# A change to a kernel

A Trainium2 kernel in Tile for eight cores. Each change is traced through the code before it is run; then its result is given, and at the end why.

## The inputs

From the reference program:

~~~python
D_MODEL = 1024
BATCH = 1
SEQ = 2048
DEPTH = 1
SB_HEAD_DIM = 64
SB_WIDTH = D_MODEL // 2
SB_HEADS = SB_WIDTH // SB_HEAD_DIM
GLA_HEADS = 4
GLA_WIDTH = D_MODEL - SB_WIDTH
GLA_DV = GLA_WIDTH // GLA_HEADS
GLA_DK = GLA_DV // 2
GLA_KEY_WIDTH = GLA_HEADS * GLA_DK
GLA_GATE_RANK = 16
GLA_GATE_NORMALIZER = 16.0
GLA_CHUNK = 64
Q_BLOCK = 128
D_FF = 2816
CONV_WIDTH = 3
EPS = 1e-6
IN_SPLITS = (SB_WIDTH, SB_WIDTH, SB_WIDTH,
             GLA_KEY_WIDTH, GLA_KEY_WIDTH, GLA_WIDTH,
             GLA_GATE_RANK, GLA_WIDTH)
IN_COLS = sum(IN_SPLITS)
kernel_name = "hybrid_stickbreak_gla_convffn"
_drawn_inputs = setup_float32
def setup_float32(seed: int = 0) -> dict:
    key = jax.random.key(0)
    ks = jax.random.split(key, 16)
    nrm = lambda k, shape, s: jax.random.normal(k, shape, dtype=jnp.float32) * s
    gain = lambda k, shape: 1.0 + 0.02 * jax.random.normal(k, shape, dtype=jnp.float32)
    return {
        "x": nrm(ks[0], (BATCH, SEQ, D_MODEL), 1.0),
        "attn_norm_g": gain(ks[1], (DEPTH, D_MODEL)),
        "w_in": nrm(ks[2], (DEPTH, D_MODEL, IN_COLS), D_MODEL ** -0.5),
        "w_gate_up": nrm(ks[3], (DEPTH, GLA_GATE_RANK, GLA_KEY_WIDTH), GLA_GATE_RANK ** -0.5),
        "b_gate_up": nrm(ks[4], (DEPTH, GLA_KEY_WIDTH), 0.1),
        "sb_out_g": gain(ks[5], (DEPTH, SB_WIDTH)),
        "gla_out_g": gain(ks[6], (DEPTH, GLA_WIDTH)),
        "w_out": nrm(ks[7], (DEPTH, D_MODEL, D_MODEL), D_MODEL ** -0.5),
        "ffn_norm_g": gain(ks[8], (DEPTH, D_MODEL)),
        "w_ffn_up": nrm(ks[9], (DEPTH, D_MODEL, 2 * D_FF), D_MODEL ** -0.5),
        "conv_w": nrm(ks[10], (DEPTH, CONV_WIDTH, 2 * D_FF), CONV_WIDTH ** -0.5),
        "conv_b": nrm(ks[11], (DEPTH, 2 * D_FF), 0.01),
        "w_ffn_down": nrm(ks[12], (DEPTH, D_FF, D_MODEL), D_FF ** -0.5),
        "final_norm_g": gain(ks[13], (D_MODEL,)),
    }
def setup_float32(seed=0):
    import zlib
    import numpy as np
    out = dict(_drawn_inputs(seed))
    spreads = {}
    factors = {'b_gate_up': 3.629,
     'sb_out_g': 4.625,
     'gla_out_g': 7.774,
     'ffn_norm_g': 4.874,
     'conv_b': 8.0,
     'final_norm_g': 2.743}
    for name, (base, spread) in spreads.items():
        noise = np.random.default_rng([zlib.crc32(name.encode()), seed]).standard_normal(out[name].shape)
        drawn = base * np.exp(spread * noise) if base else spread * noise
        out[name] = __import__('jax').numpy.asarray(drawn.astype(out[name].dtype))
    for name, factor in factors.items():
        out[name] = (out[name] * factor).astype(out[name].dtype)
    return out
def setup_inputs():
    return {k: jnp.asarray(v).astype(jnp.bfloat16) for k, v in setup_float32(0).items()}
~~~

## The kernel

This version passes the check below. Parts that the changes do not touch are left out, as marked.

~~~python
import numpy as np
import ml_dtypes
import concourse.bass as bass
from concourse import mybir
F32 = mybir.dt.float32
BF16 = mybir.dt.bfloat16
F16 = mybir.dt.float16
ALU = mybir.AluOpType
ACT = mybir.ActivationFunctionType
S = 2048
D = 1024
FF = 2816
# ... lines 13 to 16 left out
ECLAMP = 1e19
TW = 264
# ... lines 19 to 21 left out
def _consts(nc):
    ident = np.eye(128, dtype=np.float32)
    u = np.arange(128)[:, None]
    s = np.arange(128)[None, :]
    strict = (u < s).astype(np.float32)
    gla = ((u <= s) & (u // 64 == s // 64)).astype(np.float32)
    lo = np.zeros((128, 128), np.float32)
    lo[:64, :] = 1.0
    ones = np.ones((128, 128), np.float32)
    gla4 = np.tile(gla, (1, 4))
    scan = np.tile((np.arange(512) % 64 != 0).astype(np.float32)[None, :], (128, 1))
    cb = np.concatenate([ident, strict, lo, ones, gla4, scan], 1).astype(ml_dtypes.bfloat16)
    tri = (u >= s).astype(np.float32)
    ch = np.concatenate([tri, ones], 1).astype(np.float16)
    sel = np.zeros((8, 22, 8), np.float32)
    for r in range(8):
        for j in range(2):
            if r > 0:
                sel[r, 2 * r + j, j] = 1.0
            for c in range(1, 4):
                sel[r, 14 + 2 * c + j, 2 * c + j] = 1.0
    sel = sel.astype(ml_dtypes.bfloat16)
    return (
        nc.inline_tensor(cb, name="cst_bf"),
        nc.inline_tensor(ch, name="cst_h"),
        nc.inline_tensor(sel, name="cst_sel"),
    )
def kernel(tc, ins, outs):
    nc = tc.nc
    x = ins["x"]
    out = outs[0]
    pid = nc.partition_id()
    hh = pid // 2
    cb_d, ch_d, sel_d = _consts(nc)
    pers = tc.alloc_tile_pool(name="pers", bufs=1)
    p2 = tc.alloc_tile_pool(name="p2", bufs=1)
    p1 = tc.alloc_tile_pool(name="p1", bufs=1, side="right")
    ps = tc.alloc_tile_pool(name="ps", bufs=1, space=bass.MemoryType.PSUM)
    nc.scalar.preload_act_table_set("natural_log_exp_and_others")
    cb = pers.tile([128, 1536], BF16, name="cb")
    xn = pers.tile([128, 2, D], BF16, name="xn")
    def xload(c, eng):
        eng.dma_start(
            out=xn[(c % 2) * 64:(c % 2) * 64 + 64, c // 2, :],
            in_=x[0, bass.ds(pid * 64 + c * 512, 64), :],
        )
    stg0 = p1.tile([8, 128], BF16, name="stg0")
    xload(0, nc.sync)
    xload(1, nc.scalar)
    nc.sync.dma_start(out=cb[:, 0:128], in_=cb_d[:, 0:128])
    nc.scalar.dma_start(out=stg0[:], in_=ins["attn_norm_g"][0, :].rearrange("(r p) -> r p", p=128))
    xload(2, nc.sync)
    xload(3, nc.scalar)
    ident = cb[:, 0:128]
    m_strict = cb[:, 128:256]
    ones_lo = cb[:, 256:384]
    ones_b = cb[:, 384:512]
    m_gla4 = cb[:, 512:1024]
    m_scan = cb[:, 1024:1536]
    ch = pers.tile([128, 256], F16, name="ch")
    tri_h = ch[:, 0:128]
    ones_h = ch[:, 128:256]
    w1 = p1.tile([128, 8, 512], BF16, name="w1")
    wlr = p1.tile([128, 8, 16], BF16, name="wlr")
    wg = p1.tile([16, 64], BF16, name="wg")
    w_in = ins["w_in"]
    def wcol(dst, off, n, eng):
        eng.dma_start(out=dst, in_=w_in[0, :, bass.ds(off, n)].rearrange("(k p) c -> p k c", p=128))
    wcol(w1[:, :, 0:64], pid * 64, 64, nc.sync)
    wcol(w1[:, :, 64:128], pid * 64 + 512, 64, nc.sync)
    wcol(w1[:, :, 384:448], pid * 64 + 1024, 64, nc.sync)
    wcol(w1[:, :, 448:512], pid * 64 + 2048, 64, nc.sync)
    nc.sync.dma_start(out=wlr[:], in_=w_in[0, :, 2560:2576].rearrange("(k p) c -> p k c", p=128))
    nc.sync.dma_start(out=wg[:], in_=ins["w_gate_up"][0, :, bass.ds(hh * 64, 64)])
    wcol(w1[:, :, 320:384], pid * 64 + 2576, 64, nc.sync)
    wcol(w1[:, :, 128:192], hh * 64 + 1536, 64, nc.sync)
    wcol(w1[:, :, 192:256], hh * 64 + 1792, 64, nc.sync)
    nc.sync.dma_start(out=ch[:], in_=ch_d[:, :])
    nc.sync.dma_start(out=cb[:, 128:1536], in_=cb_d[:, 128:1536])
    bgb = pers.tile([128, 1], BF16, name="bgb")
    gout = pers.tile([128, 1], BF16, name="gout")
    nc.sync.dma_start(out=bgb[0:64, :], in_=ins["b_gate_up"][0, bass.ds(hh * 64, 64)].rearrange("(p o) -> p o", o=1))
    nc.sync.dma_start(out=gout[0:64, :], in_=ins["sb_out_g"][0, bass.ds(pid * 64, 64)].rearrange("(p o) -> p o", o=1))
# ... lines 105 to 114 stand in the diff
    for t in range(2):
        sq = p1.tile([128, D], BF16, name="sqx", tag="sqx", bufs=1)
        ssq = p1.tile([128, 1], F32, name="ssqx", tag="ssqx", bufs=2)
        nc.scalar.activation(sq[:], xn[:, t, :], ACT.Square, accum_out=ssq[:])
        rs = p1.tile([128, 1], F32, name="rsx", tag="rsx", bufs=2)
        nc.scalar.activation(rs[:], ssq[:], ACT.Ln, scale=1.0 / D, bias=epst[:])
        nc.scalar.activation(rs[:], rs[:], ACT.Exp, scale=-0.5)
        if t == 0:
            pt = psum([128, 8], BF16, "mm", 2)
            nc.tensor.transpose(pt[:], stg0[:], ident[0:8, 0:8])
            nc.vector.tensor_copy(g1[:], pt[:])
        xs = p1.tile([128, D], BF16, name="xs", tag="xs", bufs=2)
        nc.vector.tensor_scalar(xs[:], xn[:, t, :], rs[:], None, ALU.mult)
        pT = psum([128, 8, 128], BF16, "z", 2)
        for k in range(8):
            nc.tensor.transpose(pT[:, k, :], xs[:, k * 128:(k + 1) * 128], ident)
        for c2 in range(2):
            nc.vector.tensor_tensor(
                hown[:, 2 * t + c2, :, :].rearrange("p t k -> p k t"),
                pT[:, :, c2 * 64:c2 * 64 + 64],
                g1[:].unsqueeze(2).to_broadcast([128, 8, 64]),
                ALU.mult,
            )
    def bcast(pairs, **kw):
        with tc.collective(replica_groups=GROUPS, shared_outs=[d for d, _ in pairs], sems=len(pairs)) as cc:
            incs = [
                cc.remote_dma_broadcast_einops(d, sr, remote_sem=sm, **kw)
                for (d, sr), sm in zip(pairs, cc.sems)
            ]
            for (d, _), sm, inc in zip(pairs, cc.sems, incs):
                cc.wait_inc(sm, inc, acquire=[d])
    bcast(
        [
            (hT[:, c].rearrange("p r t k -> p r (t k)"), hown[:, c].rearrange("p t k -> p (t k)"))
            for c in range(4)
        ],
        repeat="R p f -> S p R f",
    )
    bgf = pers.tile([128, 1], F32, name="bgf")
    nc.vector.tensor_scalar(bgf[0:64, :], bgb[0:64, :], -1.0, None, ALU.mult)
    nc.vector.memset(bgf[64:128, :], 0.0)
# ... lines 156 to 161 stand in the diff
    Pv = p2.tile([64, 32, 2, 64], BF16, name="Pv")
    dec = p2.tile([64, 32], F32, name="dec")
# ... lines 164 to 170 stand in the diff
    nc.gpsimd.memset(kn2[0:64, :, 1, :], 0.0)
    rcv_g = pers.tile([128, 8, TW], BF16, name="rcv_g")
    oT = pers.tile([128, 8, TW], BF16, name="oT")
# ... lines 174 to 180 stand in the diff
    def up_load(dst, i0, n, k, eng):
        return eng.dma_start(
            out=dst[:, k, :, :],
            in_=w_up[0, k * 128:(k + 1) * 128, :].rearrange("p (h c) -> p h c", h=2)[:, :, i0 * 128:(i0 + n) * 128],
        )
    gate_inst = None
    late = []
    stgA = p2.tile([88, 128], BF16, name="stgA")
    stgB = p2.tile([96, 128], BF16, name="stgB")
    nc.sync.dma_start(out=stgA[:], in_=ins["conv_w"][0, 0:2, :].rearrange("t (r p) -> (t r) p", p=128))
    nc.sync.dma_start(out=stgB[0:44, :], in_=ins["conv_w"][0, 2, :].rearrange("(r p) -> r p", p=128))
    nc.sync.dma_start(out=stgB[44:88, :], in_=ins["conv_b"][0, :].rearrange("(r p) -> r p", p=128))
    nc.sync.dma_start(out=stgB[88:96, :], in_=ins["ffn_norm_g"][0, :].rearrange("(r p) -> r p", p=128))
    cw = pers.tile([128, 184], F32, name="cw")
    xh = pers.tile([22, D], BF16, name="xh")
    nc.vector.memset(xh[0:2, :], 0.0)
    for r in range(1, 8):
        nc.scalar.dma_start(out=xh[2 * r:2 * r + 2, :], in_=x[0, r * 64 - 2:r * 64, :])
    for c in range(1, 4):
        nc.scalar.dma_start(out=xh[14 + 2 * c:16 + 2 * c, :], in_=x[0, bass.ds(pid * 64 + (c * 512 - 2), 2), :])
# ... lines 201 to 234 stand in the diff
                c = c0
# ... lines 236 to 371 stand in the diff
            for a in range(2):
                n = 8 * c + 2 * t + a
# ... lines 374 to 469 stand in the diff
        p3 = tc.alloc_tile_pool(name="p3", bufs=1, side="right")
        wuB = p3.tile([128, 8, 2, (NI - NA) * 128], BF16, name="wuB")
# ... lines 472 to 502 stand in the diff
            mybir.DependencyInfo(mybir.DependencyClass.Sync, mybir.DependencyReason.DATA), reason="late weights",
        )
    exchange([3], False)
    p2.release()
    p4 = tc.alloc_tile_pool(name="p4", bufs=1)
    actT = p4.tile([128, NI, 256], BF16, name="actT")
    early = p4.tile([128, NE, 2, 192], BF16, name="early")
    def ffn_up(i, c0, n, tags, hold=False):
        nt = n * 66
        cols = slice(c0 * 66, c0 * 66 + nt)
        wt, ii = (wuA, i) if i < NA else (wuB, i - NA)
        res = []
        for hx in range(2):
            f = hx * NI + i
            p = psum([128, 512], F32, tags[(2 * i + hx) % len(tags)], 2)
            for k in range(8):
                nc.tensor.matmul(
                    p[:, 0:nt], wt[:, k, hx, ii * 128:(ii + 1) * 128], x1g[:, k, cols], start=(k == 0), stop=(k == 7)
                )
            pv = p[:, 0:nt].rearrange("p (c t) -> p c t", t=66)
            cv = p4.tile([128, 4, 64], F32, name="cv", tag="cv", bufs=3)
            nc.scalar.activation(
                cv[:, 0:n, :], pv[:, :, 2:66], ACT.Identity, bias=cw[:, 132 + f:133 + f], scale=cw[:, 88 + f:89 + f]
            )
            nc.vector.scalar_tensor_tensor(
                cv[:, 0:n, :], pv[:, :, 1:65], cw[:, 44 + f:45 + f], cv[:, 0:n, :], ALU.mult, ALU.add
            )
            if hold:
                c2 = early[:, i, hx, :].rearrange("p (c t) -> p c t", t=64)
            elif hx == 0:
                c2 = p4.tile([128, 4, 64], F32, name="c2", tag="c2", bufs=2)
            else:
                c2 = p4.tile([128, 4, 64], BF16, name="c3", tag="c3", bufs=3)
            nc.vector.scalar_tensor_tensor(
                c2[:, 0:n, :], pv[:, :, 0:64], cw[:, f:f + 1], cv[:, 0:n, :], ALU.mult, ALU.add
            )
            res.append(c2)
        if hold:
            return
        sl = p4.tile([128, 4, 64], BF16, name="sl", tag="sl", bufs=3)
        nc.scalar.activation(sl[:, 0:n, :], res[0][:, 0:n, :], ACT.Silu)
        nc.vector.tensor_tensor(
# ... lines 545 to 553 stand in the diff
    x1c = p4.tile([128, 8, 256], BF16, name="x1c")
    for m in range(8):
        nc.gpsimd.tensor_copy(
            x1c[:, m, :].rearrange("p (c t) -> p c t", t=64),
            x1[:, m, :].rearrange("p (c t) -> p c t", t=66)[:, :, 2:66],
        )
    wd = p4.tile([128, NI, D], BF16, name="wd")
    for q in range(2):
        nc.sync.dma_start(
            out=wd[:, q * 11:(q + 1) * 11, :],
            in_=ins["w_ffn_down"][0, q * 1408:(q + 1) * 1408, :].rearrange("(i p) d -> p i d", p=128),
        )
# ... lines 566 to 574 stand in the diff
    nhalf = p4.tile([128, 1], F32, name="nhalf")
    nc.vector.memset(nhalf[:], -0.5)
    for t in range(2):
        sqj = p4.tile([128, 512], BF16, name="sqj", tag="sqj", bufs=1)
        s2 = p4.tile([128, 2], F32, name="s2", tag="s2", bufs=2)
        pp = []
        for n2 in range(2):
            p = psum([128, 512], F32, "z" if n2 == 0 else "L", 2)
            pp.append(p)
            for m in range(4):
                nc.tensor.matmul(
                    p[:, m * 128:(m + 1) * 128],
                    x1c[:, 4 * n2 + m, t * 128:(t + 1) * 128],
                    ident,
                    start=(m == 0), stop=False, skip_group_check=True,
                )
            for i in range(NI):
                nc.tensor.matmul(
                    p[:], actT[:, i, t * 128:(t + 1) * 128], wd[:, i, n2 * 512:(n2 + 1) * 512],
                    start=False, stop=(i == NI - 1), skip_group_check=True,
                )
            nc.scalar.activation(sqj[:], p[:], ACT.Square, accum_out=s2[:, n2:n2 + 1])
        rr = p4.tile([128, 1], F32, name="rr", tag="rr", bufs=2)
        nc.vector.tensor_tensor(rr[:], s2[:, 0:1], s2[:, 1:2], ALU.add)
        nc.vector.tensor_scalar(rr[:], rr[:], 1.0 / D, EPS, ALU.mult, ALU.add)
        nc.gpsimd.tensor_tensor(rr[:], rr[:], nhalf[:], ALU.pow)
        for n2 in range(2):
            nc.vector.scalar_tensor_tensor(
                yb[:, t, n2 * 512:(n2 + 1) * 512], pp[n2][:], rr[:], gfin[:, n2 * 512:(n2 + 1) * 512], ALU.mult, ALU.mult
            )
        every = p5.tile([128, 8, D], BF16, name="every", tag="every", bufs=2)
        bcast([(every[:], yb[:, t, :])], repeat="R p f -> S p R f")
        for c2 in range(2):
            (nc.sync if c2 == 0 else nc.scalar).dma_start(
                out=out[0, :, :].rearrange("(c r t) d -> c t r d", r=8, t=64)[2 * t + c2],
                in_=every[c2 * 64:(c2 + 1) * 64, :, :],
            )
    ps.release()
    p4.release()
    p5.release()
    pers.release()
~~~

## The check

Each version is built for the chip and then run in the instruction-level simulator with its race detector on. The run must end, and the outputs must be finite and agree with the reference within bounds. A version can fail by a data race, a semaphore race, a deadlock, NaN or inf, wrong values, a read of memory that it has not written, or a refusal by the build. The simulator fills memory that was never written with NaN and refuses most reads of bytes that still belong to an earlier tile. Tile gives a tile its slot at its first write; tiles of one tag take their slots in the order in which the code first writes them, while other ready work may be reordered; a deadlock over slots is found when the kernel is built.

## Change 1, to the kernel above

~~~diff
--- before.py
+++ after.py
@@ -105,10 +105,11 @@
     nc.sync.dma_start(out=gout[64:128, :], in_=ins["gla_out_g"][0, bass.ds(pid * 64, 64)].rearrange("(p o) -> p o", o=1))
     epst = pers.tile([128, 1], F32, name="epst")
     nc.vector.memset(epst[:], EPS)
-    wm = p1.tile([128, 512], BF16, name="wm")
+    wm = p1.tile([128, 256], BF16, name="wm")
     nc.vector.memset(wm[:], 0.5)
+    banks = {"mm": 1, "my": 1, "g": 1, "O": 1, "z": 2, "L": 2}
     def psum(shape, dt, tag, bufs):
-        return ps.tile(shape, dt, name=tag, tag=tag, bufs=bufs)
+        return ps.tile(shape, dt, name=tag, tag=tag, bufs=banks[tag])
     hT = p1.tile([128, 4, 8, 64, 8], BF16, name="hT")
     hown = p1.tile([128, 4, 64, 8], BF16, name="hown")
     g1 = p1.tile([128, 8], F32, name="g1")
@@ -156,6 +157,10 @@
     goutf = pers.tile([128, 1], F32, name="goutf")
     nc.vector.tensor_copy(goutf[0:64, :], gout[0:64, :])
     nc.vector.tensor_scalar(goutf[64:128, :], gout[64:128, :], -1.0, None, ALU.mult)
+    wmp = psum([128, 512], F32, "L", 2)
+    with tc.high_priority(offset=-300):
+        for _ in range(60):
+            nc.tensor.matmul(wmp[:, 0:256], wm[:, 0:128], wm[:], start=True, stop=True)
     qd = p2.tile([64, S], BF16, name="qd")
     kiT = p2.tile([64, S], BF16, name="kiT")
     kn2 = p2.tile([128, 16, 2, 64], BF16, name="kn2")
@@ -164,7 +169,7 @@
     qk = p2.tile([128, S], BF16, name="qk")
     kT = p2.tile([128, S], BF16, name="kT")
     vn = p2.tile([128, 16, 192], BF16, name="vn")
-    snd_s = p2.tile([64, 4, 8, 66], BF16, name="snd_s")
+    snd_s = [p2.tile([64, 8, 66], BF16, name=f"snd_s{c}") for c in range(4)]
     nc.gpsimd.memset(kT[64:128, :], 0.0)
     nc.gpsimd.memset(Pv[:, 0, :, :], 0.0)
     nc.gpsimd.memset(kn2[64:128, :, 0, :], 0.0)
@@ -174,7 +179,7 @@
     snd_g = pers.tile([128, 8, 4, 66], BF16, name="snd_g")
     x1 = pers.tile([128, 8, TW], BF16, name="x1")
     nc.vector.memset(snd_g[:, 0, 0, 0:2], 0.0)
-    nc.vector.memset(snd_s[:, 0, 0, 0:2], 0.0)
+    nc.vector.memset(snd_s[0][:, 0, 0:2], 0.0)
     wo = pers.tile([128, 8, D], BF16, name="wo")
     wuA = pers.tile([128, 8, 2, NA * 128], BF16, name="wuA")
     w_up = ins["w_ffn_up"]
@@ -201,34 +206,50 @@
     sel = pers.tile([22, 8], BF16, name="sel")
     nc.scalar.dma_start(out=sel[:], in_=sel_d[bass.ds(pid, 1), :, :].rearrange("o a b -> (o a) b"))
     W = p2
+    class Queue:
+        def __init__(self, eng):
+            self._eng = eng
+        def __getattr__(self, name):
+            fn = getattr(self._eng, name)
+            def call(*a, **k):
+                return tc.keep_in_program_order(fn(*a, **k))
+            return call
+    T, V, A, G = Queue(nc.tensor), Queue(nc.vector), Queue(nc.scalar), Queue(nc.gpsimd)
     def exchange(chunks, with_gla):
-        pairs = [(oT[0:64, :, c * 66:(c + 1) * 66], snd_s[:, c]) for c in chunks]
+        pairs = [(oT[0:64, :, c * 66:(c + 1) * 66], snd_s[c][:]) for c in chunks]
         if with_gla:
             pairs.append((rcv_g[:], snd_g[:].rearrange("p s c t -> p s (c t)")))
         bcast(pairs, rearrange="R p S f -> S p R f")
     x1g = snd_g[:].rearrange("p s c t -> p s (c t)")
     x1q = rcv_g
     rfb = pers.tile([128, TW], BF16, name="rfb")
+    gate = []
+    st = [None]
     def gla_norm():
         for h in range(4):
             pg = psum([128, 512], F32, "g", 1)
             for a in range(2):
-                nc.tensor.matmul(pg[:, 0:TW], ones_lo, rcv_g[:, 2 * h + a, :], start=(a == 0), stop=(a == 1))
+                T.matmul(pg[:, 0:TW], ones_lo, rcv_g[:, 2 * h + a, :], start=(a == 0), stop=(a == 1))
             rg = pers.tile([128, TW], F32, name="rg", tag="rg", bufs=1)
-            nc.scalar.activation(rg[64:128, :], pg[64:128, 0:TW], ACT.Ln, scale=1.0 / 128, bias=epst[64:128, :])
-            nc.scalar.activation(rg[64:128, :], rg[64:128, :], ACT.Exp, scale=-0.5)
-            for a in range(2):
-                nc.vector.tensor_tensor(oT[64:128, 2 * h + a, :], rcv_g[64:128, 2 * h + a, :], rg[64:128, :], ALU.mult)
+            yield
+            A.activation(rg[64:128, :], pg[64:128, 0:TW], ACT.Ln, scale=1.0 / 128, bias=epst[64:128, :])
+            yield
+            A.activation(rg[64:128, :], rg[64:128, :], ACT.Exp, scale=-0.5)
+            yield
+            V.tensor_tensor(
+                oT[64:128, 2 * h:2 * h + 2, :], rcv_g[64:128, 2 * h:2 * h + 2, :],
+                rg[64:128, :].unsqueeze(1).to_broadcast([64, 2, TW]), ALU.mult,
+            )
     def w_out(c0, n, mg, act, tags):
         nt = n * 66
         cols = slice(c0 * 66, c0 * 66 + nt)
         for gi, m0 in enumerate(range(0, 8, mg)):
-            p = psum([128, 512], F32, tags[gi % len(tags)], 2)
+            p = psum([128, 512], F32, tags[gi % len(tags)], None)
             for mi in range(mg):
                 ms = slice((m0 + mi) * 128, (m0 + mi + 1) * 128)
                 b0 = mi * nt
                 pv = p[:, b0:b0 + nt].rearrange("p (c t) -> p c t", t=66)
-                nc.tensor.matmul(
+                T.matmul(
                     pv[:, :, 0:2], xh[:, ms], sel[:, 2 * c0:2 * (c0 + n)].rearrange("p (c j) -> p c j", j=2),
                     start=(mi == 0), stop=False, skip_group_check=True,
                 )
@@ -236,136 +257,159 @@
                 while c < c0 + n:
                     w = 2 if (c % 2 == 0 and c + 1 < c0 + n) else 1
                     o0 = (c % 2) * 64
-                    nc.tensor.matmul(
+                    T.matmul(
                         pv[:, c - c0:c - c0 + w, 2:66], xn[:, c // 2, ms], ident[:, o0:o0 + w * 64],
                         start=False, stop=False, skip_group_check=True,
                     )
                     c += w
                 for r in range(8):
-                    nc.tensor.matmul(
+                    T.matmul(
                         p[:, b0:b0 + nt], wo[:, r, ms], oT[:, r, cols], start=False, stop=(r == 7), skip_group_check=True
                     )
+                if not act:
+                    yield
             pp = p[:, 0:mg * nt].rearrange("p (m t) -> p m t", m=mg)
-            nc.vector.tensor_copy(x1[:, m0:m0 + mg, cols], pp)
+            xs_, xg_ = x1[:, m0:m0 + mg, cols], x1g[:, m0:m0 + mg, cols]
+            gcol = cw[:, 176 + m0:176 + m0 + mg].unsqueeze(2).to_broadcast([128, mg, nt])
+            V.tensor_copy(xs_, pp)
             if act:
-                nc.scalar.activation(x1q[:, m0:m0 + mg, cols], pp, ACT.Square)
-                eng = nc.vector
+                A.activation(x1q[:, m0:m0 + mg, cols], pp, ACT.Square)
+                V.tensor_tensor(xg_, xs_, gcol, ALU.mult)
             else:
-                eng = nc.gpsimd
-                eng.tensor_tensor(x1q[:, m0:m0 + mg, cols], x1[:, m0:m0 + mg, cols], x1[:, m0:m0 + mg, cols], ALU.mult)
-            eng.tensor_tensor(
-                x1g[:, m0:m0 + mg, cols], x1[:, m0:m0 + mg, cols],
-                cw[:, 176 + m0:176 + m0 + mg].unsqueeze(2).to_broadcast([128, mg, nt]), ALU.mult,
-            )
+                G.tensor_tensor(x1q[:, m0:m0 + mg, cols], xs_, xs_, ALU.mult)
+                G.tensor_tensor(xg_, xs_, gcol, ALU.mult)
+        if not act:
+            for _ in range(4):
+                yield
         p = psum([128, 512], F32, "g", 1)
         for m in range(8):
-            nc.tensor.matmul(p[:, 0:nt], ones_b, x1q[:, m, cols], start=(m == 0), stop=(m == 7))
+            T.matmul(p[:, 0:nt], ones_b, x1q[:, m, cols], start=(m == 0), stop=(m == 7))
+        yield
         rf = pers.tile([128, TW], F32, name="rg", tag="rg", bufs=1)
-        nc.scalar.activation(rf[:, 0:nt], p[:, 0:nt], ACT.Ln, scale=1.0 / D, bias=epst[:])
-        nc.scalar.activation(rfb[:, cols], rf[:, 0:nt], ACT.Exp, scale=-0.5)
-        nc.vector.tensor_tensor(
+        A.activation(rf[:, 0:nt], p[:, 0:nt], ACT.Ln, scale=1.0 / D, bias=epst[:])
+        A.activation(rfb[:, cols], rf[:, 0:nt], ACT.Exp, scale=-0.5)
+        yield
+        V.tensor_tensor(
             x1g[:, :, cols], x1g[:, :, cols], rfb[:, cols].unsqueeze(1).to_broadcast([128, 8, nt]), ALU.mult
         )
-    gate = []
-    st = [None]
-    def proj(c, col):
+    def proj(c, col, tag):
         hc = hT[:, c].rearrange("p r t k -> p (r t) k")
-        p = psum([128, 512], F32, "mm", 2)
+        p = psum([128, 512], F32, tag, None)
         for k in range(8):
-            nc.tensor.matmul(p[:], w1[:, k, col:col + 128], hc[:, :, k], start=(k == 0), stop=(k == 7))
+            T.matmul(p[:], w1[:, k, col:col + 128], hc[:, :, k], start=(k == 0), stop=(k == 7))
+            if k == 3:
+                yield
         return p
-    wmp = psum([128, 512], F32, "L", 2)
-    with tc.high_priority(offset=-300):
-        for _ in range(30):
-            nc.tensor.matmul(wmp[:], wm[:, 0:128], wm[:], start=True, stop=True)
     def proj_a(c):
         cs = slice(c * 512, (c + 1) * 512)
         hc = hT[:, c].rearrange("p r t k -> p (r t) k")
-        p = proj(c, 0)
-        i0 = nc.vector.tensor_copy(qk[:, cs], p[:])
-        if c == 1:
-            gate.append(i0)
-        nc.vector.tensor_copy(kT[0:64, cs], p[64:128, :])
-        p = psum([128, 4, 128], F32, "mm", 2)
+        p = yield from proj(c, 0, "mm")
+        i0 = V.tensor_copy(qk[:, cs], p[:])
+        gate.append(i0)
+        V.tensor_copy(kT[0:64, cs], p[64:128, :])
+        yield
+        p = psum([128, 4, 128], F32, "mm", None)
         for t in range(4):
             for k in range(8):
-                nc.tensor.matmul(
+                T.matmul(
                     p[:, t, :], hc[:, t * 128:(t + 1) * 128, k], w1[:, k, 384:512], start=(k == 0), stop=(k == 7)
                 )
-        nc.vector.tensor_copy(vn[:, 4 * c:4 * c + 4, 0:128], p[:])
-        nc.gpsimd.tensor_copy(vn[:, 4 * c:4 * c + 4, 128:192], vn[:, 4 * c:4 * c + 4, 64:128])
+            yield
+        V.tensor_copy(vn[:, 4 * c:4 * c + 4, 0:128], p[:])
+        G.tensor_copy(vn[:, 4 * c:4 * c + 4, 128:192], vn[:, 4 * c:4 * c + 4, 64:128])
     def fold():
-        plr = psum([16, 8, 128], BF16, "mm", 2)
+        plr = psum([16, 8, 128], BF16, "my", None)
         for k in range(8):
-            nc.tensor.transpose(plr[:, k, :], wlr[:, k, :], ident)
+            T.transpose(plr[:, k, :], wlr[:, k, :], ident)
         lrT = p1.tile([16, 8, 128], BF16, name="lrT")
-        nc.vector.tensor_copy(lrT[:], plr[:])
-        pgw = psum([128, 8, 64], F32, "mm", 2)
+        V.tensor_copy(lrT[:], plr[:])
+        yield
+        pgw = psum([128, 8, 64], F32, "my", None)
         for k in range(8):
-            nc.tensor.matmul(pgw[:, k, :], lrT[:, k, :], wg[:], start=True, stop=True)
-        nc.vector.tensor_scalar(w1[:, :, 256:320], pgw[:], -1.0, None, ALU.mult)
-        nc.vector.tensor_scalar(w1[:, :, 320:384], w1[:, :, 320:384], -1.0, None, ALU.mult)
+            T.matmul(pgw[:, k, :], lrT[:, k, :], wg[:], start=True, stop=True)
+        V.tensor_scalar(w1[:, :, 256:320], pgw[:], -1.0, None, ALU.mult)
+        V.tensor_scalar(w1[:, :, 320:384], w1[:, :, 320:384], -1.0, None, ALU.mult)
+        yield
     def gla(c):
         cs = slice(c * 512, (c + 1) * 512)
-        p = proj(c, 256)
+        p = yield from proj(c, 256, "my")
         xm = W.tile([128, 512], F32, name="xm", tag="xm", bufs=1)
-        nc.vector.tensor_scalar(xm[:], p[:], bgf[:], 40.0, ALU.add, ALU.min)
-        nc.scalar.activation(xm[:], xm[:], ACT.Exp)
-        nc.scalar.activation(xm[:], xm[:], ACT.Ln, bias=1.0)
+        V.tensor_scalar(xm[:], p[:], bgf[:], 40.0, ALU.add, ALU.min)
+        yield
+        A.activation(xm[:], xm[:], ACT.Exp)
+        yield
+        A.activation(xm[:], xm[:], ACT.Ln, bias=1.0)
+        yield
+        na = W.tile([64, 512], F32, name="na", tag="na", bufs=1)
+        V.scalar_tensor_tensor(na[:], p[0:64, :], bgf[0:64, :], xm[0:64, :], ALU.add, ALU.max)
         sig = W.tile([128, 512], BF16, name="sig", tag="sig", bufs=1)
-        nc.scalar.activation(sig[64:128, :], xm[64:128, :], ACT.Exp, scale=-1.0)
-        na = W.tile([64, 512], F32, name="na", tag="na", bufs=1)
-        nc.vector.scalar_tensor_tensor(na[:], p[0:64, :], bgf[0:64, :], xm[0:64, :], ALU.add, ALU.max)
+        A.activation(sig[64:128, :], xm[64:128, :], ACT.Exp, scale=-1.0)
+        yield
+        bb = W.tile([64, 512], F32, name="bb", tag="bb", bufs=1)
+        V.tensor_tensor_scan(bb[:], m_scan[0:64, :], na[:], 0.0, ALU.mult, ALU.add)
+        yield
         sog = W.tile([128, 512], BF16, name="sog", tag="sog", bufs=2)
-        nc.vector.scalar_tensor_tensor(
+        V.scalar_tensor_tensor(
             sog[64:128, :], p[64:128, :], goutf[64:128, :], sig[64:128, :], ALU.mult, ALU.mult
         )
-        bb = W.tile([64, 512], F32, name="bb", tag="bb", bufs=1)
-        nc.vector.tensor_tensor_scan(bb[:], m_scan[0:64, :], na[:], 0.0, ALU.mult, ALU.add)
         eb = W.tile([128, 512], F32, name="eb", tag="eb", bufs=1)
-        nc.scalar.activation(eb[0:64, :], bb[:], ACT.Exp, scale=-1.0 / 16)
-        nc.scalar.activation(eb[64:128, :], bb[:], ACT.Exp, scale=1.0 / 16)
-        nc.vector.tensor_copy(dec[:, 8 * c:8 * c + 8], eb[0:64, 63:512:64])
-        p = proj(c, 128)
-        nc.vector.scalar_tensor_tensor(qd[0:64, cs], p[0:64, :], 0.125, eb[0:64, :], ALU.mult, ALU.mult)
-        nc.vector.tensor_tensor(kiT[0:64, cs], p[64:128, :], eb[64:128, :], ALU.mult)
+        A.activation(eb[0:64, :], bb[:], ACT.Exp, scale=-1.0 / 16)
+        yield
+        A.activation(eb[64:128, :], bb[:], ACT.Exp, scale=1.0 / 16)
+        V.tensor_copy(dec[:, 8 * c:8 * c + 8], eb[0:64, 63:512:64])
+        p = yield from proj(c, 128, "my")
+        yield
+        V.tensor_tensor(kiT[0:64, cs], p[64:128, :], eb[64:128, :], ALU.mult)
+        yield
+        ke = W.tile([64, 8, 64], BF16, name="ke", tag="ke", bufs=1)
+        V.tensor_tensor(
+            ke[:], kiT[0:64, cs].rearrange("p (n t) -> p n t", t=64),
+            dec[:, 8 * c:8 * c + 8].unsqueeze(2).to_broadcast([64, 8, 64]), ALU.mult,
+        )
+        V.scalar_tensor_tensor(qd[0:64, cs], p[0:64, :], 0.125, eb[0:64, :], ALU.mult, ALU.mult)
+        yield
         pk = psum([128, 4, 64], BF16, "g", 1)
         for t in range(4):
-            nc.tensor.transpose(pk[:, t, :], kiT[0:64, c * 512 + t * 128:c * 512 + (t + 1) * 128], ident[0:64, 0:64])
-        nc.vector.tensor_copy(kn2[0:64, 4 * c:4 * c + 4, 0, :], pk[0:64])
-        nc.vector.tensor_copy(kn2[64:128, 4 * c:4 * c + 4, 1, :], pk[64:128])
+            T.transpose(
+                pk[:, t, :], ke[:, 2 * t:2 * t + 2, :].rearrange("p a b -> p (a b)"), ident[0:64, 0:64]
+            )
+        V.tensor_copy(kn2[0:64, 4 * c:4 * c + 4, 0, :], pk[0:64])
+        V.tensor_copy(kn2[64:128, 4 * c:4 * c + 4, 1, :], pk[64:128])
+        yield
         pkv = psum([64, 8, 64], F32, "g", 1)
         for t in range(4):
             for a in range(2):
-                nc.tensor.matmul(
+                T.matmul(
                     pkv[:, 2 * t + a, :], kn2[:, 4 * c + t, a, :], vn[:, 4 * c + t, 64:128], start=True, stop=True
                 )
+        yield
         Tc = W.tile([64, 8, 64], F32, name="Tc", tag="Tc", bufs=2)
         for n in range(8):
             g = 8 * c + n
             if g == 0:
-                nc.vector.tensor_copy(Tc[:, 0, :], pkv[:, 0, :])
+                V.tensor_copy(Tc[:, 0, :], pkv[:, 0, :])
             else:
                 prv = Tc[:, n - 1, :] if n else st[0][:, 7, :]
-                nc.vector.scalar_tensor_tensor(Tc[:, n, :], prv, dec[:, g - 1:g], pkv[:, n, :], ALU.mult, ALU.add)
+                V.scalar_tensor_tensor(Tc[:, n, :], prv, dec[:, g:g + 1], pkv[:, n, :], ALU.mult, ALU.add)
+            if n % 2 == 1:
+                yield
         st[0] = Tc
         n0 = 8 * c
         n1 = min(8 * c + 8, 31)
-        nc.gpsimd.tensor_tensor(
-            Pv[:, n0 + 1:n1 + 1, :, :],
-            Tc[:, 0:n1 - n0, :].unsqueeze(2).to_broadcast([64, n1 - n0, 2, 64]),
-            dec[:, n0:n1].unsqueeze(2).unsqueeze(3).to_broadcast([64, n1 - n0, 2, 64]),
-            ALU.mult,
+        G.tensor_copy(
+            Pv[:, n0 + 1:n1 + 1, :, :], Tc[:, 0:n1 - n0, :].unsqueeze(2).to_broadcast([64, n1 - n0, 2, 64])
         )
         pa = psum([128, 4, 128], F32, "g", 1)
         for t in range(4):
             b0 = c * 512 + t * 128
-            nc.tensor.matmul(pa[:, t, :], kiT[:, b0:b0 + 128], qd[:, b0:b0 + 128], start=True, stop=True)
+            T.matmul(pa[:, t, :], kiT[:, b0:b0 + 128], qd[:, b0:b0 + 128], start=True, stop=True)
         am = W.tile([128, 4, 128], BF16, name="am", tag="am", bufs=1)
-        nc.vector.tensor_tensor(am[:].rearrange("p a b -> p (a b)"), pa[:].rearrange("p a b -> p (a b)"), m_gla4, ALU.mult)
+        V.tensor_tensor(am[:].rearrange("p a b -> p (a b)"), pa[:].rearrange("p a b -> p (a b)"), m_gla4, ALU.mult)
+        yield
+        yield
         po = psum([128, 512], F32, "g", 1)
         for t in range(4):
-            nc.tensor.matmul(
+            T.matmul(
                 po[:, t * 128:(t + 1) * 128], vn[:, 4 * c + t, 64:192], am[:, t, :],
                 start=(t == 0), stop=False, skip_group_check=True,
             )
@@ -374,96 +418,128 @@
                 if n == 0:
                     continue
                 q0 = t * 128 + a * 64
-                nc.tensor.matmul(
+                T.matmul(
                     po[:, q0:q0 + 64],
                     Pv[:, n, :, :].rearrange("p a b -> p (a b)"),
                     qd[:, c * 512 + q0:c * 512 + q0 + 64],
                     start=False, stop=True, skip_group_check=True,
                 )
-        nc.scalar.activation(
-            snd_g[0:64, :, c, 2:66], po[0:64, :].rearrange("p (a b) -> p a b", a=8), ACT.Square
-        )
-        nc.vector.tensor_tensor(
+        yield
+        A.activation(snd_g[0:64, :, c, 2:66], po[0:64, :].rearrange("p (a b) -> p a b", a=8), ACT.Square)
+        V.tensor_tensor(
             snd_g[64:128, :, c, 2:66],
             po[64:128, :].rearrange("p (a b) -> p a b", a=8),
             sog[64:128, :].rearrange("p (a b) -> p a b", a=8),
             ALU.mult,
         )
-        nc.gpsimd.tensor_copy(snd_g[:, 1:8, c, 0:2], snd_g[:, 0:7, c, 64:66])
+        G.tensor_copy(snd_g[:, 1:8, c, 0:2], snd_g[:, 0:7, c, 64:66])
         if c:
-            nc.gpsimd.tensor_copy(snd_g[:, 0, c, 0:2], snd_g[:, 7, c - 1, 64:66])
+            G.tensor_copy(snd_g[:, 0, c, 0:2], snd_g[:, 7, c - 1, 64:66])
+        yield
     def params():
-        pw = psum([128, 96], BF16, "g", 1)
-        nc.tensor.transpose(pw[:, 0:88], stgA[:], ident[0:88, 0:88])
-        nc.vector.tensor_copy(cw[:, 0:88], pw[:, 0:88])
-        pw = psum([128, 96], BF16, "g", 1)
-        nc.tensor.transpose(pw[:], stgB[:], ident[0:96, 0:96])
-        nc.vector.tensor_copy(cw[:, 88:184], pw[:])
-    def attn(c):
-        pO = psum([128, 4, 64], F32, "O", 1)
-        R = None
+        pw = psum([128, 96], BF16, "mm", None)
+        T.transpose(pw[:, 0:88], stgA[:], ident[0:88, 0:88])
+        V.tensor_copy(cw[:, 0:88], pw[:, 0:88])
+        yield
+        pw = psum([128, 96], BF16, "mm", None)
+        T.transpose(pw[:], stgB[:], ident[0:96, 0:96])
+        V.tensor_copy(cw[:, 88:184], pw[:])
+        yield
+    def sb_norm(c, onf):
+        oss = W.tile([128, 4], F32, name="oss", tag="oss", bufs=2)
+        for t in range(4):
+            osq = W.tile([128, 64], BF16, name="osq", tag="osq", bufs=4)
+            V.scalar_tensor_tensor(
+                osq[:], onf[:, t, :], 1.0, onf[:, t, :], ALU.mult, ALU.mult, accum_out=oss[:, t:t + 1]
+            )
+        yield
+        A.activation(oss[:], oss[:], ACT.Ln, scale=1.0 / 64, bias=epst[:])
+        A.activation(oss[:], oss[:], ACT.Exp, scale=-0.5)
+        yield
+        onb = W.tile([128, 4, 64], BF16, name="onb", tag="onb", bufs=1)
+        V.tensor_tensor(onb[:], onf[:], oss[:].unsqueeze(2).to_broadcast([128, 4, 64]), ALU.mult)
+        yield
+        pot = psum([64, 4, 128], BF16, "mm", None)
+        for t in range(4):
+            T.transpose(pot[:, t, :], onb[:, t, :], ident)
+        yield
+        V.tensor_scalar(
+            snd_s[c][:, :, 2:66], pot[:].rearrange("p a (b t) -> p (a b) t", t=64), goutf[0:64, :], None, ALU.mult
+        )
+        V.tensor_copy(snd_s[c][:, 1:8, 0:2], snd_s[c][:, 0:7, 64:66])
+        if c:
+            V.tensor_copy(snd_s[c][:, 0, 0:2], snd_s[c - 1][:, 7, 64:66])
+    class Blk:
+        pass
+    blocks = []
+    for c in range(4):
         for j in range(4 * c + 3, -1, -1):
-            i = j - 4 * c
-            q0 = max(0, 128 * i)
-            z = psum([128, 512], F32, "z", 2)
-            nc.tensor.matmul(z[:, q0:], kT[:, j * 128:(j + 1) * 128], qk[:, c * 512 + q0:(c + 1) * 512], start=True, stop=True)
-            e = W.tile([128, 512], BF16, name="e", tag="e", bufs=3)
-            nc.scalar.activation(e[:, q0:], z[:, q0:], ACT.Exp, scale=0.125)
-            if i >= 0:
-                nc.vector.scalar_tensor_tensor(e[:, q0:q0 + 128], e[:, q0:q0 + 128], ECLAMP, m_strict, ALU.min, ALU.mult)
-                if q0 + 128 < 512:
-                    nc.vector.tensor_scalar(e[:, q0 + 128:], e[:, q0 + 128:], ECLAMP, None, ALU.min)
-            else:
-                nc.vector.tensor_scalar(e[:], e[:], ECLAMP, None, ALU.min)
-            sp = W.tile([128, 512], F16, name="sp", tag="sp", bufs=3)
-            nc.scalar.activation(sp[:, q0:], e[:, q0:], ACT.Ln, bias=1.0)
-            L = psum([128, 512], F32, "L", 2)
-            last = R is None
-            nc.tensor.matmul(L[:, q0:], tri_h, sp[:, q0:], start=True, stop=last, skip_group_check=True)
-            r0 = q0 + 128 if i >= 0 else 0
-            if not last:
-                nc.tensor.matmul(L[:, r0:], ones_h, R[:, r0:], start=False, stop=True, skip_group_check=True)
-            if j > 0:
-                Rn = W.tile([128, 512], F16, name="R", tag="R", bufs=3)
-                if i >= 0:
-                    nc.vector.tensor_copy(Rn[:, q0:q0 + 128], sp[:, q0:q0 + 128])
-                    if r0 < 512:
-                        nc.vector.tensor_tensor(Rn[:, r0:], R[:, r0:], sp[:, r0:], ALU.add)
-                else:
-                    nc.gpsimd.tensor_tensor(Rn[:], R[:], sp[:], ALU.add)
-                R = Rn
-            g = W.tile([128, 512], BF16, name="gg", tag="gg", bufs=2)
-            nc.scalar.activation(g[:, q0:], L[:, q0:], ACT.Exp, scale=-1.0)
-            w = W.tile([128, 512], BF16, name="ww", tag="ww", bufs=3)
-            nc.vector.tensor_tensor(w[:, q0:], e[:, q0:], g[:, q0:], ALU.mult)
-            for t in range(max(i, 0), 4):
-                nc.tensor.matmul(
-                    pO[:, t, :], w[:, t * 128:(t + 1) * 128], vn[:, j, 0:64],
-                    start=(j == 4 * c + 3), stop=(j == 0), skip_group_check=True,
-                )
-            for fn in hooks.get((c, j), ()):
-                fn()
-        oss = W.tile([128, 4], F32, name="oss", tag="oss", bufs=2)
-        osq = W.tile([128, 64], BF16, name="osq", tag="osq", bufs=2)
-        onf = W.tile([128, 4, 64], F32, name="onf", tag="onf", bufs=1)
-        nc.vector.tensor_copy(onf[:], pO[:])
-        for t in range(4):
-            nc.vector.scalar_tensor_tensor(
-                osq[:], onf[:, t, :], 1.0, onf[:, t, :], ALU.mult, ALU.mult, accum_out=oss[:, t:t + 1]
-            )
-        nc.scalar.activation(oss[:], oss[:], ACT.Ln, scale=1.0 / 64, bias=epst[:])
-        nc.scalar.activation(oss[:], oss[:], ACT.Exp, scale=-0.5)
-        onb = W.tile([128, 4, 64], BF16, name="onb", tag="onb", bufs=1)
-        nc.vector.tensor_tensor(onb[:], onf[:], oss[:].unsqueeze(2).to_broadcast([128, 4, 64]), ALU.mult)
-        pot = psum([64, 4, 128], BF16, "g", 1)
-        for t in range(4):
-            nc.tensor.transpose(pot[:, t, :], onb[:, t, :], ident)
-        nc.vector.tensor_scalar(
-            snd_s[:, c, :, 2:66], pot[:].rearrange("p a (b t) -> p (a b) t", t=64), goutf[0:64, :], None, ALU.mult
-        )
-        nc.vector.tensor_copy(snd_s[:, c, 1:8, 0:2], snd_s[:, c, 0:7, 64:66])
-        if c:
-            nc.vector.tensor_copy(snd_s[:, c, 0, 0:2], snd_s[:, c - 1, 7, 64:66])
+            b = Blk()
+            b.c, b.j, b.i = c, j, j - 4 * c
+            b.q0 = max(0, 128 * b.i)
+            b.first, b.last = j == 4 * c + 3, j == 0
+            blocks.append(b)
+    NB = len(blocks)
+    def at(k):
+        return blocks[k] if 0 <= k < NB else None
+    def st_z(b):
+        b.z = psum([128, 512], F32, "z", None)
+        T.matmul(
+            b.z[:, b.q0:], kT[:, b.j * 128:(b.j + 1) * 128], qk[:, b.c * 512 + b.q0:(b.c + 1) * 512], start=True, stop=True
+        )
+    def st_e(b):
+        e = b.e = W.tile([128, 512], BF16, name="e", tag="e", bufs=5)
+        q0 = b.q0
+        A.activation(e[:, q0:], b.z[:, q0:], ACT.Exp, scale=0.125)
+        if b.i >= 0:
+            V.scalar_tensor_tensor(e[:, q0:q0 + 128], e[:, q0:q0 + 128], ECLAMP, m_strict, ALU.min, ALU.mult)
+            if q0 + 128 < 512:
+                V.tensor_scalar(e[:, q0 + 128:], e[:, q0 + 128:], ECLAMP, None, ALU.min)
+        else:
+            V.tensor_scalar(e[:], e[:], ECLAMP, None, ALU.min)
+    def st_sp(b):
+        b.sp = W.tile([128, 512], F16, name="sp", tag="sp", bufs=3)
+        A.activation(b.sp[:, b.q0:], b.e[:, b.q0:], ACT.Ln, bias=1.0)
+    def st_R(k):
+        b, pb = blocks[k], at(k - 1)
+        if b.last:
+            return
+        Rn = b.R = W.tile([128, 512], F16, name="R", tag="R", bufs=3)
+        q0 = b.q0
+        if b.i >= 0:
+            V.tensor_copy(Rn[:, q0:q0 + 128], b.sp[:, q0:q0 + 128])
+            if q0 + 128 < 512:
+                V.tensor_tensor(Rn[:, q0 + 128:], pb.R[:, q0 + 128:], b.sp[:, q0 + 128:], ALU.add)
+        else:
+            G.tensor_tensor(Rn[:], pb.R[:], b.sp[:], ALU.add)
+    def st_L(k):
+        b, pb = blocks[k], at(k - 1)
+        b.L = psum([128, 512], F32, "L", None)
+        T.matmul(b.L[:, b.q0:], tri_h, b.sp[:, b.q0:], start=True, stop=b.first, skip_group_check=True)
+        if not b.first:
+            r0 = b.q0 + 128 if b.i >= 0 else 0
+            T.matmul(b.L[:, r0:], ones_h, pb.R[:, r0:], start=False, stop=True, skip_group_check=True)
+    def st_g(b):
+        b.g = W.tile([128, 512], BF16, name="gg", tag="gg", bufs=2)
+        A.activation(b.g[:, b.q0:], b.L[:, b.q0:], ACT.Exp, scale=-1.0)
+    def st_w(b):
+        b.w = W.tile([128, 512], BF16, name="ww", tag="ww", bufs=2)
+        V.tensor_tensor(b.w[:, b.q0:], b.e[:, b.q0:], b.g[:, b.q0:], ALU.mult)
+    pOs = [None]
+    norms = []
+    def st_av(b):
+        if b.first:
+            pOs[0] = psum([128, 4, 64], F32, "O", 1)
+        pO = pOs[0]
+        for t in range(max(b.i, 0), 4):
+            T.matmul(
+                pO[:, t, :], b.w[:, t * 128:(t + 1) * 128], vn[:, b.j, 0:64],
+                start=b.first, stop=b.last, skip_group_check=True,
+            )
+        if b.last:
+            onf = W.tile([128, 4, 64], F32, name="onf", tag="onf", bufs=1)
+            V.tensor_copy(onf[:], pO[:])
+            norms.append(sb_norm(b.c, onf))
     def big_weights():
         nonlocal p3, wuB
         p1.release()
@@ -472,31 +548,58 @@
         for k in range(8):
             up_load(wuB, NA, NI - NA, k, nc.sync)
     p3 = wuB = None
-    def exch_a():
+    def stream_x():
+        yield from proj_a(1)
+        yield from proj_a(2)
+        yield from params()
+        yield from proj_a(3)
+    def stream_y():
+        yield from fold()
+        for c in range(4):
+            yield from gla(c)
+        yield
         exchange(range(3), True)
-    hooks = {
-        (0, 2): [lambda: proj_a(1)],
-        (0, 0): [fold],
-        (1, 6): [lambda: gla(0)],
-        (1, 4): [lambda: proj_a(2)],
-        (1, 1): [params],
-        (2, 10): [lambda: gla(1)],
-        (2, 8): [lambda: proj_a(3)],
-        (2, 3): [lambda: gla(2)],
-        (3, 14): [lambda: gla(3), exch_a, big_weights],
-        (3, 6): [gla_norm],
-        (3, 3): [lambda: w_out(0, 3, 2, False, ["mm"])],
-    }
-    proj_a(0)
-    attn(0)
+        big_weights()
+        for _ in range(6):
+            yield
+        yield from gla_norm()
+        yield from w_out(0, 3, 2, False, ["my", "mm"])
+    sx, sy = stream_x(), stream_y()
+    def pull(s, n=1):
+        for _ in range(n):
+            if next(s, "end") == "end":
+                return
+    for _ in proj_a(0):
+        pass
     late.append(nc.sync.dma_start(out=wo[0:64, :, :], in_=ins["w_out"][0, 0:512, :].rearrange("(s p) d -> p s d", p=64)))
     late.append(nc.sync.dma_start(out=wo[64:128, :, :], in_=ins["w_out"][0, 512:1024, :].rearrange("(s p) d -> p s d", p=64)))
     for k in range(8):
         late.append(up_load(wuA, 0, NA, k, nc.sync))
-    attn(1)
-    attn(2)
-    attn(3)
-    gate_inst = gate[0]
+    for k in range(-2, NB + 3):
+        def on(d, fn):
+            if 0 <= k + d < NB:
+                fn(k + d)
+        on(-1, st_L)
+        on(2, lambda q: st_z(blocks[q]))
+        on(-2, lambda q: st_w(blocks[q]))
+        on(1, lambda q: st_e(blocks[q]))
+        if k >= 0:
+            pull(sy)
+        on(0, lambda q: st_sp(blocks[q]))
+        on(0, st_R)
+        pull(sx, 2 if k < 2 else 1)
+        on(-1, lambda q: st_g(blocks[q]))
+        if k >= 0:
+            pull(sy)
+        on(-2, lambda q: st_av(blocks[q]))
+        if norms:
+            pull(norms[-1])
+        if k >= 0 and k % 2 == 0:
+            pull(sy)
+    for s in (sx, sy, *norms):
+        for _ in s:
+            pass
+    gate_inst = gate[1]
     for ld in late:
         tc.add_manual_dep(
             ld.ins, gate_inst.ins.name,
@@ -545,9 +648,10 @@
             actT[:, i, c0 * 64:(c0 + n) * 64].rearrange("p (c t) -> p c t", t=64), sl[:, 0:n, :], res[1][:, 0:n, :], ALU.mult
         )
     with tc.high_priority(offset=400):
-        w_out(3, 1, 4, True, ["z"])
+        for _ in w_out(3, 1, 4, True, ["z"]):
+            pass
     for i in range(NE):
-        ffn_up(i, 0, 3, ["mm"], hold=True)
+        ffn_up(i, 0, 3, ["mm", "my"], hold=True)
     for i in range(0, NE, 3):
         nc.scalar.activation(early[:, i:i + 3, 0, :], early[:, i:i + 3, 0, :], ACT.Silu)
         nc.vector.tensor_tensor(actT[:, i:i + 3, 0:192], early[:, i:i + 3, 0, :], early[:, i:i + 3, 1, :], ALU.mult)
@@ -566,9 +670,9 @@
     gfin = p4.tile([128, D], BF16, name="gfin")
     nc.sync.dma_start(out=gfin[:], in_=ins["final_norm_g"][:].unsqueeze(0).to_broadcast([128, D]))
     for i in range(NE):
-        ffn_up(i, 3, 1, ["mm", "z", "L"])
+        ffn_up(i, 3, 1, ["mm", "z", "L", "my", "z", "L"])
     for i in range(NE, NI):
-        ffn_up(i, 0, 4, ["mm", "z", "L"])
+        ffn_up(i, 0, 4, ["mm", "z", "L", "my", "z", "L"])
     p3.release()
     p5 = tc.alloc_tile_pool(name="p5", bufs=1, side="right")
     yb = xn
~~~

### Trace

1. The hunks, in order.
 - `wm` shrinks to 256 columns. `psum()` now ignores its `bufs` argument and takes `banks[tag]`: mm 1, my 1, g 1, O 1, z 2, L 2.
 - The warm-up on tag L moves earlier, with 60 matmuls of 256 columns.
 - `snd_s` becomes four tiles `[64, 8, 66]`, and its memset goes to `snd_s[0]`.
 - `Queue` wraps four engines in `tc.keep_in_program_order`. `gla_norm`, `w_out`, `proj`, `proj_a`, `fold`, `gla` and `params` become generators.
 - GLA now multiplies by decay through `ke` before the transpose. `dec` indices change and `Pv` becomes a copy.
 - `attn` is split into stages `st_z` to `st_av` over 40 blocks, with `sb_norm` as a generator. Tag e has 5 slots, ww 2, osq 4.
 - The hooks give way to streams x and y, pulled in a loop over `k`. `gate_inst` becomes `gate[1]`.
 - The tail drains `w_out` and adds tag my to the `ffn_up` lists.

2. PSUM space. 1+1+1+1+2+2 = 8 banks, and the Trainium skill's PSUM page gives 8 banks of 2 KiB. The largest tiles are `[128, 512]` F32 and `[128, 8, 128]` BF16, each 2048 bytes per partition. The total fits exactly.

3. Warm-up. `wmp[:, 0:256]` takes `wm[:, 0:128]` as weights and `wm[:]` as 256 moving columns. `wm` is filled by `nc.vector.memset(wm[:], 0.5)`. The shapes agree, and nothing reads `wmp`.

4. `snd_s`. Columns 2:66 of each chunk are written by `V.tensor_scalar(snd_s[c][:, :, 2:66], ...)`, rows 1 to 7 of columns 0:2 by the next copy, and row 0 by the memset for chunk 0 or by `snd_s[c - 1][:, 7, 64:66]` otherwise. The exchange sends `snd_s[c][:]`, 8 × 66 = 528 elements per partition. All of it is written before use if the norms run in order.

5. GLA algebra. Before, T_g = dec[g-1]·T_{g-1} + kv_g and `Pv[g+1] = T_g·dec[g]`. Now `ke = kiT·dec`, so pkv is dec[g]·kv_g, and T_g = dec[g]·T_{g-1} + dec[g]·kv_g, which is the old product. `Pv` copying T_g is therefore right. `ke[:, 2t:2t+2, :]` is 128 tokens on 64 partitions, so its transpose is `[128, 64]`, matching `pk[:, t, :]`. This place holds.

6. Stage order in attention. In trip k the issue order is L(k-1), z(k+2), w(k-2), e(k+1), sp(k), R(k), g(k-1), av(k-2).
 - z has two slots: z(k+2) reuses the slot of z(k), whose `st_e` ran in trip k-1. Closed.
 - L(k-1) reuses the slot of L(k-3), read by `st_g` in trip k-2. Closed.
 - e is live from trip k-1 to k+2, four tiles at most against 5 slots.
 - gg: g(k-1) reuses the slot of g(k-3), read by `st_w` in trip k-1 before it. Closed.
 - R: `st_L(k-1)` reads R(k-2), and three slots suffice.

7. Tag my. Only stream y writes it before the tail: `fold`, then both `proj` calls of each `gla`, then `w_out`. The first `gla` tile is last read by the `sog` instruction, issued before the second `proj(c, 128, "my")`. Tag g is likewise used by stream y alone, in sequence. No crossing occurs there.

8. Tag mm, with one bank. From the loop over `k` to the tail, its users are stream x (`proj_a`, `params`), `sb_norm` (`pot`) and later `w_out`. Streams x and `sb_norm` interleave, and `proj` suspends halfway: `if k == 3: yield`, with its tile open. Can `pot` be issued while such a tile is open?

9. Yields of stream x. One `proj_a` gives 1 in `proj`, 1 after the copies of qk and kT, and 4 in the `t` loop: 6. The vn copies follow the last yield.
 - `proj_a(1)`: yields 1 to 6.
 - `proj_a(2)`: 7 to 12.
 - `params`: 13 and 14.
 - `proj_a(3)`: 15 to 20.
 Pull 15 thus runs from the end of `params` through matmuls 0 to 3 of chunk 3's qk projection and stops with its mm tile open.

10. When pull 15 happens. `pull(sx, 2 if k < 2 else 1)` is not guarded by `k >= 0`. Trips -2, -1, 0 and 1 give 2 each: 8 after k=1. Then 9 at k=2, 10 at k=3, 11 at k=4, 12 at k=5, 13 at k=6, 14 at k=7, 15 at k=8.

11. When `pot` happens. Chunk 0 holds blocks 0 to 3. `st_av(blocks[3])` runs at k=5 through `on(-2, ...)`, and there `norms.append(sb_norm(...))`. The same trip does `pull(norms[-1])`.
 - k=5: osq squares, yield.
 - k=6: Ln and Exp, yield.
 - k=7: `onb`, yield.
 - k=8: `pot = psum([64, 4, 128], BF16, "mm", None)`, four `T.transpose`, yield.
 Both meet in trip k=8, with `pull(sx)` before the norm pull.

12. The resulting TensorE order.
 - k=8: matmuls 0 to 3 of p (tag mm, the only slot), later the four transposes into `pot` (tag mm).
 - k=9: at `pull(sx)`, matmuls 4 to 7 of p, then `V.tensor_copy(qk[:, cs], p[:])` and the kT copy.
 `pot`'s first write needs p's slot released. That release depends on every accessor of p, including matmuls 4 to 7 and both copies. All eight matmuls and the transposes go through `T`, so `keep_in_program_order` puts matmul 4 behind the transposes.

13. Could the scheduler escape by moving matmuls 4 to 7 ahead of `pot`? Other ready work may be reordered, but `return tc.keep_in_program_order(fn(*a, **k))` is applied to each instruction of `T` to fix exactly that order. Could another slot serve? `banks["mm"]` is 1, whatever the caller passes. The cycle is pot → release of p → matmul 4 of p → pot, with nothing outside it able to break it.

14. Remaining crossings. Chunk 1 ends at block 11, so its norm starts at k=13 and `pot` comes at k=16. Stream x ends at pull 21, k=14. Chunk 2's `pot` is at k=28. Stream y takes 2.5 pulls per trip; `fold` plus four `gla` of 20 or so yields each fill it until past k=30, so `w_out` is not yet on mm. Chunk 3's norm is drained after stream y. Only k=8 crosses.

15. Weighing. The PSUM count, the GLA algebra and the halos hold. The mm crossing at k=8 follows from fixed counts of yields and holds on every core and schedule, given that the queue order is enforced as named. A cycle over slots is found when the kernel is built, before any value is computed. The forecast is a deadlock over the single mm slot between `proj_a(3)` and chunk 0's `pot`.

Verdict before the run: it deadlocks (chance of passing: 7 in 100).

### Result

The version deadlocked.

~~~text
concourse.bass_interp.DeadlockException: Deadlock detected!
Tile mm_761 (needed by I-762, InstMatmult from kernel.py::215) is waiting for a slot of tag 'mm' (without tag= or offset=, a tile's tag is its name) of pool 'ps' (bufs=1); all of that tag's slots are held by mm_739.
If the tiles on a line above must be live at the same time, raise bufs= for their tag or give some of them another tag.
Core 0, ins I-763, InstMatmult from kernel.py::215 deadlocked waiting for instruction I-762, InstMatmult from kernel.py::215 to start in instruction I-763
Core 0, ins I-764, InstMatmult from kernel.py::215 deadlocked waiting for instruction I-762, InstMatmult from kernel.py::215 to start in instruction I-764
Core 0, ins I-780, InstMatmult from kernel.py::215 deadlocked waiting for instruction I-773, InstMatmult from kernels/tile_own_9
~~~

## Trying a fix

Steps 11 to 13 found it: `mm_739` is chunk 3's qk projection, `mm_761` is `pot`, and I-762 to I-764 are its transposes. The repair needs a slot free throughout `pot`: tag L has two, with none live when a norm is pulled.

~~~diff
--- before.py
+++ after.py
@@ -460,5 +460,5 @@
         V.tensor_tensor(onb[:], onf[:], oss[:].unsqueeze(2).to_broadcast([128, 4, 64]), ALU.mult)
         yield
-        pot = psum([64, 4, 128], BF16, "mm", None)
+        pot = psum([64, 4, 128], BF16, "L", None)
         for t in range(4):
             T.transpose(pot[:, t, :], onb[:, t, :], ident)
~~~

L(k-1) is read by `st_g` before the norm pull of trip k. `pot` then holds one slot while L(k) uses the other, and L(k+1) comes after the copies of `pot`. From the loop over `k` to the tail, tag mm is left to stream x, then `w_out`. PSUM stays at 8 banks. Exchange falls at k=34, after chunk 2's norm at k=29. The remaining risk is a hidden fault, such as SBUF space or the late weights' edge to a later `gate[1]`. Chance of passing: 85 in 100.

The patched version passed the check.

The pass confirms that `pot` on tag L breaks the cycle. It also clears the risks named in the forecast for the check; the patched version was not run on a chip. The patch cures the fault and keeps the change's streams and bank split. It gives up one spare L slot while each `pot` is live. Dropping `if k == 3: yield` alone would not do, since the vn projection's mm tile would then be open at k=8.

## Why change 1 failed

The rule comes from the code and the message: where one engine's program order is kept, a tile in a tag's only slot never frees it if its remaining ordered work follows the next tile's first write.

Before the change two things protected these lines. `proj` issued its eight matmuls without suspending, and `pot` came at the end of `attn` on tag g, whose earlier tiles had all of their uses issued by then. The suspended generators and the move of `pot` to the single mm slot took both away, and `Queue` fixed the order of the matmuls and the transposes.

On a chip. The build stops while the instructions are being ordered, so no program exists and nothing reaches a chip.

The trace in hindsight. The forecast was right. Steps 9 to 12 decided it: 6 + 6 + 2 yields place pull 15 at the start of `proj_a(3)`, the pulls reach 15 at k=8, and `pot` falls in that same trip. All of them recount correctly. Step 13 rested on the name `keep_in_program_order`, whose body is left out. The slot that `mm_739` never gives back agrees with it, though the printed waits do not identify that of matmul 4. Step 14's claim that only k=8 crosses also recounts: the other norms reach `pot` at k=16, k=28 and after stream y. The patched version passed with the bank count, the decay algebra and the four `snd_s` tiles unchanged, which settles the doubts about them for the check.

To carry over. When generators are interleaved and each engine's program order is kept, count the yields for every tag cut to one slot, and check whether a tile whose writes or reads are not all issued at a yield is followed by another generator's first write to that tag before its own remaining instructions.
